# A change to a kernel

A Trainium2 kernel in Tile for eight cores. Each change is traced through the code before it is run; then its result is given, and at the end why.

## The inputs

From the reference program:

~~~python
D_MODEL = 2048
BATCH = 1
SEQ = 256
DEPTH = 1
CTX_LEN = 256
GRID_W = 64
N_BRANCH = 4
BRANCH_W = D_MODEL // N_BRANCH
GROUP_W = 128
N_GROUPS = BRANCH_W // GROUP_W
N_IN_SLICES = 8
IN_W = N_IN_SLICES * BRANCH_W
POOL_WINDOWS = (2, 4, 8, 16)
CHUNK = 128
CONV_W = 4
LRU_C = 8.0
NA_HEADS = N_GROUPS
NA_HEAD_DIM = GROUP_W
NA_WIN_R = 8
NA_WIN_C = 16
D_FF = -(-(8 * D_MODEL) // (3 * 256)) * 256
EPS = 1e-6
NEG_INF = -1e30
kernel_name = "hybrid_pool_sgu_rglru_natten_gated_merge"
_drawn_inputs = setup_float32
def setup_float32(seed: int = 0) -> dict:
    key = jax.random.key(0)
    ks = jax.random.split(key, 32)
    f32 = jnp.float32
    D = D_MODEL
    def nrm(k, shape, std):
        return jax.random.normal(k, shape, f32) * std
    a_c = jax.random.uniform(ks[21], (DEPTH, 2, BRANCH_W), f32, 0.9, 0.999)
    a_base = a_c ** (1.0 / LRU_C)
    return {
        "x": nrm(ks[0], (BATCH, SEQ, D), 1.0),
        "c": nrm(ks[1], (BATCH, D), 1.0),
        "ctx": nrm(ks[2], (BATCH, CTX_LEN, D), 1.0),
        "c_ctx": nrm(ks[3], (D,), 1.0),
        "w_mod": nrm(ks[4], (DEPTH, D, 6 * D), 0.5 * D ** -0.5),
        "b_mod": nrm(ks[5], (DEPTH, 6 * D), 0.02),
        "g_mix": 1.0 + nrm(ks[6], (DEPTH, D), 0.02),
        "g_ffn": 1.0 + nrm(ks[7], (DEPTH, D), 0.02),
        "g_final": 1.0 + nrm(ks[8], (D,), 0.02),
        "w_in": nrm(ks[9], (DEPTH, D, IN_W), D ** -0.5),
        "w_pool": nrm(ks[10], (DEPTH, N_GROUPS, GROUP_W, GROUP_W), GROUP_W ** -0.5),
        "pool_scale": 1.0 + nrm(ks[11], (DEPTH, BRANCH_W), 0.1),
        "gmlp_ln_g": 1.0 + nrm(ks[12], (DEPTH, BRANCH_W), 0.02),
        "w_sp": nrm(ks[13], (DEPTH, N_GROUPS, CHUNK, CHUNK), CHUNK ** -0.5),
        "b_sp": 1.0 + nrm(ks[14], (DEPTH, N_GROUPS, CHUNK), 0.1),
        "conv_w": nrm(ks[15], (DEPTH, CONV_W, BRANCH_W), CONV_W ** -0.5),
        "conv_b": nrm(ks[16], (DEPTH, BRANCH_W), 0.02),
        "w_rg": nrm(ks[17], (DEPTH, 2, N_GROUPS, GROUP_W, GROUP_W), GROUP_W ** -0.5),
        "b_rg": nrm(ks[18], (DEPTH, 2, BRANCH_W), 0.1),
        "w_ig": nrm(ks[19], (DEPTH, 2, N_GROUPS, GROUP_W, GROUP_W), GROUP_W ** -0.5),
        "b_ig": nrm(ks[20], (DEPTH, 2, BRANCH_W), 0.1),
        "lru_lam": jnp.log(a_base) - jnp.log1p(-a_base),
        "rpb": nrm(ks[22], (DEPTH, NA_HEADS, 2 * NA_WIN_R - 1, 2 * NA_WIN_C - 1), 0.1),
        "w_branch": nrm(ks[23], (DEPTH, N_BRANCH, BRANCH_W, D), BRANCH_W ** -0.5),
        "w_gate": nrm(ks[24], (DEPTH, D, N_BRANCH, D), D ** -0.5),
        "w_out": nrm(ks[25], (DEPTH, D, D), D ** -0.5),
        "w_ffn_gate": nrm(ks[26], (DEPTH, D, D_FF), D ** -0.5),
        "w_ffn_up": nrm(ks[27], (DEPTH, D, D_FF), D ** -0.5),
        "w_ffn_down": nrm(ks[28], (DEPTH, D_FF, D), D_FF ** -0.5),
    }
def setup_float32(seed=0):
    import zlib
    import numpy as np
    out = dict(_drawn_inputs(seed))
    spreads = {}
    factors = {'g_mix': 5.79,
     'g_ffn': 33.597,
     'g_final': 23.021,
     'pool_scale': 14.576,
     'gmlp_ln_g': 67.16,
     'b_sp': 14.015,
     'b_rg': 23.971,
     'b_ig': 20.673,
     'rpb': 200.0,
     'conv_b': 10.387}
    for name, (base, spread) in spreads.items():
        noise = np.random.default_rng([zlib.crc32(name.encode()), seed]).standard_normal(out[name].shape)
        drawn = base * np.exp(spread * noise) if base else spread * noise
        out[name] = __import__('jax').numpy.asarray(drawn.astype(out[name].dtype))
    for name, factor in factors.items():
        out[name] = (out[name] * factor).astype(out[name].dtype)
    return out
def setup_inputs():
    return {k: jnp.asarray(v).astype(jnp.bfloat16) for k, v in setup_float32(0).items()}
~~~

## The kernel

This version passes the check below. Parts that the changes do not touch are left out, as marked.

~~~python
from contextlib import ExitStack
from concourse import mybir
import concourse.bass as bass
AF = mybir.ActivationFunctionType
OP = mybir.AluOpType
BF = mybir.dt.bfloat16
F32 = mybir.dt.float32
ET = mybir.EngineType
AX = ("core_a", "core_b", "hbm")
GX = ("core_a", "core_b")
G8 = [list(range(8))]
EPS = 1e-6
NEG = -1e30
FB = 704
def input_shard_spec():
    return {
        "ctx": (None, AX, None),
        "w_gate": (None, None, None, AX),
        "w_branch": (None, None, None, AX),
        "w_out": (None, None, AX),
        "w_ffn_gate": (None, None, AX),
        "w_ffn_up": (None, None, AX),
# ... lines 23 to 37 left out
def kernel(tc, ins, outs):
    nc = tc.nc
    V, S, PE, PL, SP = nc.vector, nc.scalar, nc.tensor, nc.gpsimd, nc.sync
    es = ExitStack()
    with es:
        p1 = es.enter_context(tc.sbuf_pool(name="p1", bufs=1, reuse_waits="tile"))
        ring = es.enter_context(tc.sbuf_pool(name="ring", bufs=6))
        psp = es.enter_context(tc.psum_pool(name="psp", bufs=8))
        keep = late = fp = p1
        def bank(dt=F32):
            return psp.tile([128, 512] if dt == F32 else [128, 1024], dt, name="ps", tag="ps")
        hx = keep.tile([128, 8, 516], BF, name="hx")
        cx = keep.tile([128, 8, 512], BF, name="cx")
        m1g = keep.tile([128, 8, 4, 2], F32, name="m1g")
        m2g = keep.tile([128, 8, 4], F32, name="m2g")
        stg = keep.tile([128, 8, 4], F32, name="stg")
        ag = [keep.tile([128, 8, 6 + h, 128], BF, name=f"ag{h}") for h in range(2)]
        rx, rc = ag[0][:, :, 0:2, :].rearrange("p r a b -> p r (a b)"), ag[1][:, :, 5:7, :].rearrange("p r a b -> p r (a b)")
        yg = ag[1][:, :, 0:5, :].rearrange("p r a b -> p r (a b)")
        mgg = [hx[:, :, h * 256:h * 256 + 256].rearrange("p r (a b) -> p r a b", a=2) for h in range(2)]
        xg = [cx[:, :, h * 256:h * 256 + 256].rearrange("p r (a b) -> p r a b", a=2) for h in range(2)]
        fo0, fo = hx[:, :, 0:260], [cx[:, :, c * 130:c * 130 + 130] for c in range(2)]
        shared = [hx, cx, m1g, m2g, stg, *ag]
        cc = es.enter_context(tc.collective(replica_groups=G8, sems=21, shared_outs=[t[:] for t in shared]))
        incs = {}
        def send(i, dst, src, a2a=False):
            pat = "R p S f -> S p R f" if a2a else "R p f -> S p R f"
            if len(dst.shape) == 4:
                dst = dst.rearrange("p r a b -> p r (a b)")
            kw = {"rearrange": pat} if a2a else {"repeat": pat}
            incs[i] = (cc.remote_dma_broadcast_einops(dst, src, remote_sem=cc.sems[i], **kw), dst)
        def wait(i):
            inc, dst = incs[i]
            cc.wait_inc(cc.sems[i], inc, acquire=[dst])
# ... lines 72 to 75 left out
        xcn = ring.tile([128, 2, 2048], BF, name="rg", tag="rg")
        xc, xn = xcn[0:64, 0, :], xcn[0:64, 1, :]
        S.dma_start(out=xcn[32:64, 0, :], in_=ins["ctx"][0])
        vr1 = keep.tile([48, 128], BF, name="vr1")
        S.dma_start(out=vr1[0:16, :], in_=rows(ins["c"][0]))
        S.dma_start(out=vr1[16:32, :], in_=rows(ins["c_ctx"][:]))
        S.dma_start(out=vr1[32:48, :], in_=rows(ins["g_mix"][0]))
        ident = keep.tile([128, 128], BF, name="ident")
# ... lines 84 to 86 left out
        epst = keep.tile([128, 1], F32, name="epst")
        V.memset(epst[:], EPS)
        ones = keep.tile([128, 128], BF, name="ones")
        V.memset(ones[:], 1.0)
        tab = keep.tile([128, 3, 8], F32, name="tab")
# ... lines 92 to 96 left out
        cv = keep.tile([128, 3, 1], F32, name="cv")
        V.tensor_copy(cv[:], tab[:, :, bass.ds(pv, 1)])
        hw, hh, fl = cv[:, 0, :], cv[:, 1, :], cv[:, 2, :]
        vr2 = keep.tile([26, 128], BF, name="vr2")
        vr4 = keep.tile([8, 128], BF, name="vr4")
        vr3 = keep.tile([4, 128], BF, name="vr3")
        VC1 = keep.tile([128, 48], F32, name="VC1")
        VC2 = keep.tile([128, 38], F32, name="VC2")
        tiny = keep.tile([128, 2], F32, name="tiny")
        scr = keep.tile([1, 128], BF, name="scr")
        with tc.manual_schedule(engines={ET.PE, ET.SP, ET.Pool, ET.DVE, ET.Activation}):
            nthr = [0]
            def hold(ap):
                i = nthr[0]
                nthr[0] += 1
                SP.dma_start(out=scr[0:1, i * 2:i * 2 + 2], in_=ap[0:1, 0:2])
            hist = []
            def load(out, in_, probe, depth=3):
                if len(hist) >= depth and len(hist) % 2 == 0:
                    hold(hist[-depth])
                SP.dma_start(out=out, in_=in_)
                hist.append(probe)
            wgd = ins["w_gate"][0].rearrange("(k p) n c -> p k n c", p=128)
            gw = [ring.tile([128, 16, 256], BF, name="rg", tag="rg")]
# ... lines 121 to 125 left out
            for i in range(2):
                w = ring.tile([128, 8, 512], BF, name="rg", tag="rg")
# ... lines 128 to 134 left out
            T = st(1) * 1536 + st(2) * 512 + st(4) * 1536 + st(5) * 512 - st(7) * 1024
# ... lines 136 to 142 left out
            ss = keep.tile([64, 4], F32, name="ss")
            CUT = 1152
# ... lines 145 to 154 left out
            th32 = p1.tile([128, 32], F32, name="th32")
# ... lines 156 to 160 left out
            xs = p1.tile([128, 16, 32], BF, name="xs", tag="sel")
            cs_ = p1.tile([128, 16, 32], BF, name="cs_", tag="cs")
            V.tensor_copy(xs[:], pbv[:, :, 0, :])
            send(0, hx[:, :, 0:512], xs[:].rearrange("p a b -> p (a b)"))
            sc = keep.tile([128, 2, 16], BF, name="sc")
# ... lines 166 to 168 left out
            wf = p1.tile([128, 16, 2, FB], BF, name="wf")
            win_d = ins["w_in"][0].rearrange("(k p) c -> p k c", p=128)
            winw = wf[:].rearrange("p k u c -> p (k u c)")[:, 0:8192].rearrange("p (k c) -> p k c", k=16)
            def load_win(k0, k1):
                for c, off in ((0, offP), (256, offQ)):
                    SP.dma_start(out=winw[:, k0:k1, c:c + 256], in_=win_d[:, k0:k1, bass.ds(off, 256)])
            load_win(0, 4)
            m1 = p1.tile([128, 4, 2], F32, name="m1")
            negI = p1.tile([128, 128], BF, name="negI")
# ... lines 178 to 181 left out
            D = p1.tile([128, 2, 128], F32, name="D", tag="D")
            PL.iota(D[:], pattern=[[128, 2], [-1, 128]], base=0, channel_multiplier=1,
                    allow_small_or_imprecise_dtypes=True)
            tt = p1.tile([128, 128], F32, name="tt", tag="tt")
            PL.iota(tt[:], pattern=[[1, 128]], base=0, channel_multiplier=0, allow_small_or_imprecise_dtypes=True)
            zc = p1.tile([128, 2, 260], BF, name="zc", tag="zc")
# ... lines 188 to 206 left out
            xo = p1.tile([128, 2, 256], BF, name="xo", tag="lsum")
            SP.dma_start(out=xo[:], in_=ins["x"][0].rearrange("(t p) d -> p t d", p=128)[:, :, bass.ds(pd * 256, 256)])
            wpool = p1.tile([128, 128], BF, name="wpool")
            wsp = p1.tile([128, 128], BF, name="wsp")
            wrg = p1.tile([128, 128], BF, name="wrg")
            wig = p1.tile([128, 128], BF, name="wig")
            bspb = p1.tile([128, 128], BF, name="bspb")
            biasT = p1.tile([128, 4, 64], BF, name="biasT")
            def load256(view):
                w = ring.tile([128, 16, 256], BF, name="rg", tag="rg")
                for q in range(2):
                    load(w[:, q * 8:q * 8 + 8, :], view[:, q * 8:q * 8 + 8, :], w[0:1, q * 8, 0:16])
                return w
            wm = bank()
            for _ in range(7):
                PE.matmul(wm[:], ident[:], m1w[0][:, 0, :], start=True, stop=True)
            wait(0)
            wait(1)
            hT = p1.tile([128, 16, 256], BF, name="hT", tag="hT")
            cT = p1.tile([128, 16, 256], BF, name="cT", tag="cT")
            A1 = p1.tile([128, 2, 16], F32, name="A1")
            for s in range(2):
                V.scalar_tensor_tensor(A1[:, s, :].rearrange("p (a b) -> p a b", b=4), m1g[:, 4:8, :, s], 1.0,
                                       VC1[:, 32:48].rearrange("p (a b) -> p a b", b=4), op0=OP.add, op1=OP.mult)
            def modulate(s, ks):
                src, dst = ((hx, hT), (cx, cT))[s]
                for k in ks:
                    o_ = dst[:, k, :].rearrange("p (r t) -> p r t", r=8)
                    i_ = src[:, :, k * 32:k * 32 + 32]
                    bias = m1g[:, k // 4, k % 4, s:s + 1]
                    if k % 3 == 2 and (s == 0 or k > 8):
                        S.activation(o_, i_, AF.Identity, scale=A1[:, s, k:k + 1], bias=bias)
                    else:
                        V.tensor_scalar(o_, i_, A1[:, s, k:k + 1], bias, op0=OP.mult, op1=OP.add)
            modulate(0, range(16))
            S.copy(cs_[:], pbv[:, :, 1, :])
            send(2, cx[:], cs_[:].rearrange("p a b -> p (a b)"))
            wait(2)
            hold(cs_[0:1, 0, 0:16])
            SP.dma_start(out=gw[0][:, 8:16, :], in_=wgd[:, 8:16, 0, :])
# ... lines 247 to 252 left out
            hoff = p1.tile([128, 3], F32, name="hoff")
# ... lines 254 to 258 left out
            cnt = p1.tile([128, 128], F32, name="cnt", tag="cnt")
            rcn = p1.tile([128, 128], F32, name="rcn", tag="rcn")
            lo = p1.tile([128, 128], F32, name="lo", tag="lo")
# ... lines 262 to 265 left out
            bm = p1.tile([128, 2, 128], F32, name="bm", tag="bm")
            band = p1.tile([128, 2, 128], BF, name="band")
            be = p1.tile([128, 2, 128], F32, name="be", tag="be")
# ... lines 269 to 272 left out
            dg = p1.tile([128, 4, 128], BF, name="dg", tag="dg")
            for i in range(4):
                V.tensor_scalar(dg[:, i, :], ident[:], VC2[:, 24 + i:25 + i], None, op0=OP.mult)
            lk = p1.tile([128, 3], F32, name="lk")
# ... lines 277 to 286 left out
            sx = p1.tile([128, 2, 2, 2, 2, 128], BF, name="sx", tag="b4")
# ... lines 288 to 298 left out
            gw.append(ring.tile([128, 16, 256], BF, name="rg", tag="rg"))
# ... lines 300 to 306 left out
            st6 = p1.tile([128, 2, 6], F32, name="st6")
            mv = p1.tile([128, 2, 2], F32, name="mv")
# ... lines 309 to 320 left out
            gth = keep.tile([128, 2, 4, 256], BF, name="gth")
            gstate = [0, None]
            def fill(m):
                for _ in range(m):
                    i = gstate[0]
                    if i == 128:
                        return
                    n, cb, k = i // 32, i // 16 % 2, i % 16
                    if k == 0:
                        gstate[1] = bank()
                    PE.matmul(gstate[1][:, 0:256], gw[n][:, k, cb * 128:cb * 128 + 128], hT[:, k, :], start=k == 0, stop=k == 15)
                    if k == 15:
                        S.activation(gth[:, cb, n, :], gstate[1][:, 0:256], AF.Tanh, scale=0.5)
                    gstate[0] += 1
            wait(3)
            wait(15)
            bit = lambda e: nc.s_assert_within(e, 0, 3, skip_runtime_bounds_check_because="three times one bit of pid")
            g3 = bit((pv >> 2) * 3)
# ... lines 339 to 343 left out
            sel = p1.tile([128, 3, 2, 128], BF, name="sel", tag="sel")
            hv = p1.tile([128, 3, 128], BF, name="hv")
            uq = p1.tile([128, 256], BF, name="uq", tag="uq")
            cs = p1.tile([128, 3, 2, 128], BF, name="cs", tag="cs")
            stl = p1.tile([128, 2], F32, name="stl")
            sq = p1.tile([128, 2, 2, 2, 2, 128], BF, name="sq", tag="c4")
# ... lines 350 to 354 left out
            V.tensor_copy(sel[:].rearrange("p k t c -> p k (t c)"), rx[:, bass.ds(g3, 3), :])
            wait(5)
            hold(sq[0:1, 1, 1, 1, 1, 0:16])
            load(gw[2][:, 8:16, :], wgd[:, 8:16, 2, :], gw[2][0:1, 8, 0:16])
# ... lines 359 to 363 left out
            for i in range(2):
                w = ring.tile([128, 8, 512], BF, name="rg", tag="rg")
# ... lines 366 to 369 left out
            for i in range(2):
                S.copy(hv[:, i, :], rx[:, bass.ds(g0[2 * i], 1), bass.ds(hs, 128)].rearrange("p o c -> p (o c)"))
            S.copy(uq[:], rx[:, bass.ds(g0[1], 1), :].rearrange("p o c -> p (o c)"))
            S.activation(tiny[:, 1:2], epst[:], AF.Tanh)
            V.tensor_copy(stl[:], stg[:, 6, bass.ds(h2, 2)])
            V.tensor_scalar(hv[:, 2, :], rx[:, 6, bass.ds(hb, 128)], stl[:, 0:1], stl[:, 1:2], op0=OP.subtract, op1=OP.mult)
            kT = p1.tile([128, 512], BF, name="kT", tag="kT")
            qT = p1.tile([128, 128], BF, name="qT")
            zv = p1.tile([128, 512], BF, name="zv", tag="zv")
            wspT = p1.tile([128, 128], BF, name="wspT")
            uT = p1.tile([128, 128], BF, name="uT")
            gl = p1.tile([128, 256], BF, name="gl", tag="gl")
            glh = p1.tile([128, 2, 256], BF, name="glh")
            lg = p1.tile([128, 256], BF, name="lg", tag="lg")
            gq = p1.tile([128, 256], F32, name="gq")
            nmx = p1.tile([128, 3], F32, name="nmx")
            pr = p1.tile([128, 512], BF, name="pr", tag="pr")
            prT = p1.tile([128, 4, 128], BF, name="prT", tag="prT")
            ys = p1.tile([128, 640], BF, name="ys", tag="ys")
            sg = p1.tile([128, 128], F32, name="sg", tag="tt")
            po = p1.tile([128, 128], BF, name="po")
            lrA = p1.tile([128, 4, 512], F32, name="lrA", tag="cT")
            lrB = p1.tile([128, 4, 512], F32, name="lrB", tag="lrB")
            thr, thi, t2, aa = (lrA[:, i, :] for i in range(4))
            av, sqt, hf, hbk = (lrB[:, i, :] for i in range(4))
            X, C = slice(256, 512), slice(0, 256)
            def conv(s, w):
                for i in range(4):
                    PE.matmul(pz[:, w], dg[:, i, :], zc[:, s, i:i + 256], start=i == 0, stop=i == 3)
                S.activation(zv[:, w], pz[:, w], AF.Identity, bias=VC2[:, 28:29])
            def lru_gates(w):
                PE.matmul(pR[:, w], wrg[:], zv[:, w], start=True, stop=True)
                PE.matmul(pI[:, w], wig[:], zv[:, w], start=True, stop=True)
                S.activation(thr[:, w], pR[:, w], AF.Tanh, scale=0.5, bias=lk[:, 1:2])
                S.activation(av[:, w], thr[:, w], AF.Exp, scale=lk[:, 0:1], bias=lk[:, 0:1])
                S.activation(t2[:, w], thr[:, w], AF.Tanh, scale=lk[:, 0:1], bias=lk[:, 0:1])
                S.activation(thi[:, w], pI[:, w], AF.Tanh, scale=0.5, bias=lk[:, 2:3])
            def lru_v(w):
                V.tensor_tensor(aa[:, w], av[:, w], av[:, w], op=OP.mult)
                V.scalar_tensor_tensor(aa[:, w], aa[:, w], 1.0, t2[:, w], op0=OP.add, op1=OP.mult)
            fill(24)
            pz, pR, pI = bank(), bank(), bank()
            tX = bank(BF)
            for t in range(2):
                PE.transpose(tX[:, t * 128:t * 128 + 128], sel[:, 0, t, :], ident[:])
# ... lines 415 to 422 left out
            PE.transpose(tX[:, 896:1024], hv[:, 0, :], ident[:])
            tW = bank(BF)
            PE.transpose(tW[:, 0:128], wsp[:], ident[:])
            conv(1, X)
# ... lines 427 to 429 left out
            V.tensor_copy(uT[:], tX[:, 896:1024])
            V.tensor_copy(cs[:].rearrange("p k t c -> p k (t c)"), rc[:, bass.ds(g3, 3), :])
            fill(5)
            lru_gates(X)
            fill(1)
            tC = bank(BF)
            for t in range(2):
                PE.transpose(tC[:, t * 128:t * 128 + 128], cs[:, 0, t, :], ident[:])
            for t in range(2):
                PE.transpose(tC[:, 256 + t * 128:384 + t * 128], cs[:, 1, t, :], ident[:])
            V.tensor_tensor(gq[:], lg[:], lg[:], op=OP.mult)
            V.tensor_copy(zc[:, 0, 2:258], tC[:, 0:256])
            V.tensor_copy(kT[:, X], tC[:, 256:512])
            pG = bank()
            PE.matmul(pG[:, 0:128], hv[:, 2, :], wspT[:], start=True, stop=True)
            for t in range(2):
                PE.matmul(pG[:, 128:256], rx[:, 7, t * 128:t * 128 + 128], band[:, t, :], start=t == 0, stop=t == 1)
            conv(0, C)
            pS = bank()
            PE.matmul(pS[:], qT[:], kT[:], start=True, stop=False)
            PE.matmul(pS[:, 0:256], negI[:], biasT[:].rearrange("p j k -> p (j k)"), start=False, stop=True)
            fill(2)
            lru_v(X)
# ... lines 453 to 457 left out
            lru_v(C)
            S.activation(pr[:], pS[:], AF.Exp, bias=nmx[:, 0:1], accum_out=nmx[:, 1:2])
            S.activation(gq[:], gq[:], AF.Tanh, scale=0.7978845608028654)
            V.scalar_tensor_tensor(thi[:, C], thi[:, C], 1.0, zv[:, C], op0=OP.add, op1=OP.mult)
            for w in (C, X):
                S.activation(sqt[:, w], aa[:, w], AF.Sqrt, scale=-1.0)
            V.reciprocal(nmx[:, 2:3], nmx[:, 1:2])
            V.tensor_scalar(pr[:], pr[:], nmx[:, 2:3], None, op0=OP.mult)
# ... lines 466 to 469 left out
            fill(28)
            pP = bank(BF)
            for i in range(4):
                PE.transpose(pP[:, i * 128:i * 128 + 128], pr[:, i * 128:i * 128 + 128], ident[:])
            pY = bank()
            PE.matmul(pY[:, 128:256], wpool[:], po[:], start=True, stop=True)
            S.copy(prT[:].rearrange("p a b -> p (a b)"), pP[:, 0:512])
            S.activation(ys[:, 256:384], pY[:, 128:256], AF.Copy, scale=VC2[:, 32:33])
            V.scalar_tensor_tensor(thi[:, C], thi[:, C], 0.5, sqt[:, C], op0=OP.mult, op1=OP.mult)
            V.tensor_tensor_scan(hbk[:, 0:256][:, ::-1], av[:, 0:256][:, ::-1], thi[:, 0:256][:, ::-1], 0.0, op0=OP.mult, op1=OP.add)
# ... lines 480 to 484 left out
            for i in range(4):
                v_ = sel[:, 2, i, :] if i < 2 else cs[:, 2, i - 2, :]
                PE.matmul(pY[:, 0:128], v_, prT[:, i, :], start=i == 0, stop=i == 3)
            S.copy(ys[:, 0:128], pY[:, 0:128])
# ... lines 489 to 491 left out
            V.tensor_tensor(ys[:, 384:640], hf[:, X], hbk[:, X], op=OP.add)
            send(4, yg, ys[:])
            fgd = ins["w_ffn_gate"][0].rearrange("(k p) c -> p k c", p=128)
            fud = ins["w_ffn_up"][0].rearrange("(k p) c -> p k c", p=128)
            wfl = [(c, u, q) for c in ((0, 256), (256, 704)) for q in range(2) for u in range(2)]
            def load_wf(n, free=True):
                for _ in range(n):
                    (c0, c1), u, q = wfl.pop(0)
                    o_, i_ = wf[:, q * 8:q * 8 + 8, u, c0:c1], (fgd, fud)[u][:, q * 8:q * 8 + 8, c0:c1]
                    if free:
                        SP.dma_start(out=o_, in_=i_)
                    else:
                        load(o_, i_, wf[0:1, q * 8, u, c0:c0 + 16])
            hold(ys[0:1, 384:400])
            g1w = load256(wmod[:, :, bass.ds(pd * 256 + 4096, 256)])
            wo = load256(ins["w_out"][0].rearrange("(k p) c -> p k c", p=128))
            fill(128)
            xoT = keep.tile([128, 2, 256], BF, name="xoT")
            pb = bank(BF)
            for cb in range(2):
                for t in range(2):
                    PE.transpose(pb[:, cb * 256 + t * 128:cb * 256 + t * 128 + 128], xo[:, t, cb * 128:cb * 128 + 128], ident[:])
            S.copy(xoT[:].rearrange("p a b -> p (a b)"), pb[:, 0:512])
            lsum = p1.tile([128, 4, 256], BF, name="lsum", tag="lsum")
            ygv = yg.rearrange("p (g d) f -> p g d f", d=2)
            def merge(h):
                pmm = [bank(), bank()]
                for n in (0, 1, 3, 2):
                    for cb in range(2):
                        for g in range(4):
                            mov = {0: yg[:, 2 * g + h, 256:384], 1: yg[:, 2 * g + h, 128:256],
                                   3: yg[:, 2 * g + h, 0:128], 2: lsum[:, g, h * 128:h * 128 + 128]}[n]
                            PE.matmul(pmm[cb][:, n * 128:n * 128 + 128], wb[:, n * 4 + g, cb * 128:cb * 128 + 128], mov,
                                      start=g == 0, stop=g == 3)
                prod = p1.tile([128, 2, 4, 128], F32, name="prod", tag="b4")
                md = p1.tile([128, 2, 128], BF, name="md", tag=f"md{h}")
                for cb in range(2):
                    V.scalar_tensor_tensor(prod[:, cb], gth[:, cb, :, h * 128:h * 128 + 128], 1.0,
                                           pmm[cb][:].rearrange("p (n t) -> p n t", n=4), op0=OP.add, op1=OP.mult)
                V.tensor_tensor(prod[:, :, 0:2], prod[:, :, 0:2], prod[:, :, 2:4], op=OP.add)
                V.tensor_tensor(md[:], prod[:, :, 0], prod[:, :, 1], op=OP.add)
                send(6 + h, mgg[h], md[:].rearrange("p a b -> p (a b)"))
                hold(md[0:1, 0, 0:16])
                load_wf(1)
            wait(4)
            V.tensor_tensor(lsum[:], ygv[:, :, 0, 384:640], ygv[:, :, 1, 384:640], op=OP.add)
            merge(0)
            merge(1)
            pm2 = bank()
            for j in range(4):
                for k in range(16):
                    PE.matmul(pm2[:, j:j + 1], ssw[k // 8][:, k % 8, j * 128:j * 128 + 128], sc[:, 0, k:k + 1], start=k == 0, stop=k == 15)
            pv4 = bank(BF)
            PE.transpose(pv4[:, 0:8], vr4[:, :], ident[0:8, 0:8])
            V.tensor_copy(VC2[:, 16:24], pv4[:, 0:8])
            m2 = p1.tile([128, 4], F32, name="m2")
            V.scalar_tensor_tensor(m2[:], pm2[:, 0:4], 0.5, VC2[:, 16:20], op0=OP.mult, op1=OP.add)
            send(8, m2g[:], m2[:])
            pm1b = bank()
            for j in range(2):
                for k in range(16):
                    PE.matmul(pm1b[:, j:j + 1], g1w[:, k, j * 128:j * 128 + 128], sc[:, 0, k:k + 1], start=k == 0, stop=k == 15)
            gt1 = p1.tile([128, 2], F32, name="gt1")
            V.scalar_tensor_tensor(gt1[:], pm1b[:, 0:2], 0.5, VC2[:, 20:22], op0=OP.mult, op1=OP.add)
            V.tensor_scalar(gt1[:], gt1[:], 0.5, None, op0=OP.mult)
            xm = [p1.tile([128, 2, 128], BF, name=f"xm{h}") for h in range(2)]
            def outproj(h):
                pq = bank()
                for cb in range(2):
                    for kb in range(16):
                        PE.matmul(pq[:, cb * 128:cb * 128 + 128], wo[:, kb, cb * 128:cb * 128 + 128],
                                  mgg[h][:, kb // 2, kb % 2, :], start=kb == 0, stop=kb == 15)
                for cb in range(2):
                    V.scalar_tensor_tensor(xm[h][:, cb, :], pq[:, cb * 128:cb * 128 + 128], gt1[:, cb:cb + 1],
                                           xoT[:, cb, h * 128:h * 128 + 128], op0=OP.mult, op1=OP.add)
                send(9 + h, xg[h], xm[h][:].rearrange("p a b -> p (a b)"))
                hold(xm[h][0:1, 1, 0:16])
                load_wf(1)
            wait(6)
            wait(7)
            outproj(0)
            outproj(1)
            for i in (8, 9, 10):
                wait(i)
            m2f = m2g[:].rearrange("p a b -> p (a b)")
            A2 = p1.tile([128, 16], F32, name="A2")
            V.scalar_tensor_tensor(A2[:], m2f[:, 16:32], 1.0, VC2[:, 0:16], op0=OP.add, op1=OP.mult)
            load_wf(4, False)
            gfb = keep.tile([128, 256], BF, name="gfb")
            SP.dma_start(out=gfb[:], in_=ins["g_final"][bass.ds(pd * 256, 256)].partition_broadcast(128))
            wdt = [ring.tile([128, 16, 256], BF, name="rg", tag="rg") for _ in range(3)]
            wd5 = p1.tile([128, 4, 256], BF, name="wd5")
            fdd = ins["w_ffn_down"][0].rearrange("(r f) c -> r f c", f=FB)
            for r in range(8):
                i, o = divmod(r, 3)
                load(wdt[i][:, o * 5:o * 5 + 5, :], fdd[r, 0:640, :].rearrange("(j p) c -> p j c", p=128), wdt[i][0:1, o * 5, 0:16], 4)
            for e in range(2):
                SP.dma_start(out=wd5[e * 64:e * 64 + 64], in_=fdd[:, 640:704, :].rearrange("(r e) p c -> p r e c", e=2)[:, :, e, :])
            wft = p1.tile([128, 16, 2, 64], BF, name="wft", tag="hT")
            bgu = p1.tile([128, 12], F32, name="bgu")
            act = [p1.tile([128, 6, 128], BF, name=f"act{h}", tag=("lsum", "ys")[h]) for h in range(2)]
            xA = [p1.tile([128, 16, 130], BF, name=f"xA{h}", tag=t) for h, t in ((0, "lrB"), (1, "cT"))]
            rB = [p1.tile([128, 128], F32, name=f"rB{h}", tag=("tt", "cnt")[h]) for h in range(2)]
            sqr = [None, None]
            def ffn_in(h):
                V.tensor_copy(xA[h][:, :, 128:129], m2f[:, 0:16].unsqueeze(2))
                for k in range(16):
                    V.tensor_scalar(xA[h][:, k, 0:128], xg[h][:, k // 2, k % 2, :], A2[:, k:k + 1], None, op0=OP.mult)
                sqr[h] = p1.tile([128, 8, 256], BF, name="sqr", tag=("c4", "b4")[h])
                S.activation(sqr[h][:], xg[h].rearrange("p r a b -> p r (a b)"), AF.Square)
            pjk = {}
            def ffn_pair(j0, h, kh):
                if kh == 0:
                    for j in (j0, j0 + 1):
                        pjk[h, j] = bank()
                for k in range(kh * 8, kh * 8 + 8):
                    for j in (j0, j0 + 1):
                        for u in range(2):
                            PE.matmul(pjk[h, j][:, u * 256:u * 256 + 129], wf[:, k, u, j * 128:j * 128 + 128], xA[h][:, k, 0:129],
                                      start=k == 0 and u == 0, stop=k == 15 and u == 1)
            def row_scale(g):
                pr2 = bank()
                for k in range(16):
                    PE.matmul(pr2[:, 0:128], ones[:], sqr[g][:, k // 2, k % 2 * 128:k % 2 * 128 + 128], start=k == 0, stop=k == 15)
                S.activation(rB[g][:], pr2[:, 0:128], AF.Sqrt, scale=1.0 / 2048, bias=epst[:])
                V.reciprocal(rB[g][:], rB[g][:])
            def ffn_up(h, js):
                for j in js:
                    pp = pjk[h, j] if j < 4 else bank()
                    if j < 4:
                        pass
                    elif j < 5:
                        for u in range(2):
                            for k in range(16):
                                PE.matmul(pp[:, u * 256:u * 256 + 129], wf[:, k, u, j * 128:j * 128 + 128], xA[h][:, k, 0:129],
                                          start=k == 0, stop=k == 15)
                    else:
                        for k in range(16):
                            PE.matmul(pp[:, 0:129], wft[:, k].rearrange("p u c -> p (u c)"), xA[h][:, k, 0:129],
                                      start=k == 0, stop=k == 15)
                    t1 = p1.tile([128, 2, 128], F32, name="t1", tag=("D", "bm")[j % 2])
                    s1 = p1.tile([128, 128], F32, name="s1", tag=("rcn", "lo")[j % 2])
                    if j < 5:
                        ppv = pp[:].rearrange("p (u t) -> p u t", u=2)
                        if h == 0:
                            V.tensor_copy(bgu[:, 2 * j:2 * j + 2], ppv[:, :, 128])
                        V.tensor_tensor(t1[:], ppv[:, :, 0:128], rB[h][:].unsqueeze(1).broadcast_to([128, 2, 128]), op=OP.mult)
                        S.activation(s1[:], t1[:, 0], AF.Silu, bias=bgu[:, 2 * j:2 * j + 1])
                        V.scalar_tensor_tensor(act[h][:, j, :], t1[:, 1], bgu[:, 2 * j + 1:2 * j + 2], s1[:], op0=OP.add, op1=OP.mult)
                    else:
                        for u in range(2):
                            ps_ = slice(u * 64, u * 64 + 64)
                            if h == 0:
                                V.tensor_copy(bgu[0:64, 10 + u:11 + u], pp[ps_, 128:129])
                            V.tensor_tensor(t1[0:64, u], pp[ps_, 0:128], rB[h][ps_], op=OP.mult)
                        S.activation(s1[0:64], t1[0:64, 0], AF.Silu, bias=bgu[0:64, 10:11])
                        V.scalar_tensor_tensor(s1[0:64], t1[0:64, 1], bgu[0:64, 11:12], s1[0:64], op0=OP.add, op1=OP.mult)
                        V.tensor_scalar(act[h][0:64, 5, :], s1[0:64], hoff[0:64, 2:3], None, op0=OP.mult)
                        V.tensor_scalar(act[h][64:128, 5, :], s1[0:64], hh[0:64], None, op0=OP.mult)
            xmt, gtb = [], p1.tile([128, 256], F32, name="gtb", tag="zc")
            def residual_rows(h):
                pt = bank(BF)
                for cb in range(2):
                    PE.transpose(pt[:, cb * 128:cb * 128 + 128], xm[h][:, cb, :], ident[:])
                t = p1.tile([128, 256], BF, name="xmt", tag=("gl", "lg")[h])
                S.copy(t[:], pt[:, 0:256])
                xmt.append(t)
            ffn_in(0)
            ffn_in(1)
# ... lines 661 to 663 left out
            row_scale(1)
            def send_act(i, h, q):
                send(i, ag[h][:, :, q * 2:q * 2 + 2, :], act[h][:, q * 2:q * 2 + 2, :].rearrange("p a b -> p (a b)"))
                wait(i)
            def gt2_rows():
                pm3 = bank()
                for j in range(2):
                    for k in range(16):
                        PE.matmul(pm3[:, j:j + 1], g2w[:, k, j * 128:j * 128 + 128], sc[:, 0, k:k + 1], start=k == 0, stop=k == 15)
                g2c = p1.tile([128, 2], F32, name="g2c")
                gt2 = p1.tile([128, 2, 128], BF, name="gt2")
                V.scalar_tensor_tensor(g2c[:], pm3[:, 0:2], 0.5, VC2[:, 22:24], op0=OP.mult, op1=OP.add)
                V.tensor_copy(gt2[:], g2c[:].unsqueeze(2).broadcast_to([128, 2, 128]))
                return gt2
            for q in range(3):
                if q == 1:
                    ffn_pair(2, 0, 0)
                    ffn_pair(2, 1, 0)
                for h in range(2):
                    if q < 2:
                        ffn_pair(q * 2, h, 1)
                    ffn_up(h, range(q * 2, q * 2 + 2))
                    send_act((11, 12, 16, 17, 18, 19)[q * 2 + h], h, q)
                    if q == 0 and h == 1:
                        for u in range(2):
                            PL.tensor_copy(wft[:, :, u, :], wf[:, :, u, 640:704])
            hold(act[1][64:65, 5, 0:16])
            g2w = load256(wmod[:, :, bass.ds(pd * 256 + 10240, 256)])
            residual_rows(0)
            residual_rows(1)
            S.activation(tiny[:, 0:1], epst[:], AF.Sqrt)
            ob = ring.tile([128, 2, 8, 256], BF, name="rg", tag="rg")
            so = [p1.tile([128, 2, 130], BF, name=f"so{h}") for h in range(2)]
            sm = [p1.tile([128, 4], F32, name=f"sm{h}") for h in range(2)]
            tls = [None, None]
            def down_mm(h, cs):
                po_ = bank()
                o_ = po_[:, 0:cs.stop - cs.start]
                for r, j in [(r, j) for r in range(8) for j in range(4)] + [(r, 4) for r in range(8)]:
                    PE.matmul(o_, ag[h][:, r, j, :], wdt[r // 3][:, r % 3 * 5 + j, cs], start=r == 0 and j == 0, stop=False)
                for r in range(4):
                    PE.matmul(o_, tls[h][:, r, :], wd5[:, r, cs], start=False, stop=r == 3)
                return o_
            def tail_sum(h):
                tls[h] = p1.tile([128, 4, 128], BF, name="tl", tag=("pr", "prT")[h])
                agv = ag[h][:, :, 0:6, :].rearrange("p (r e) j t -> p r e j t", e=2)
                V.tensor_tensor(tls[h][:], agv[:, :, 0, 5, :], agv[:, :, 1, 5, :], op=OP.add)
            xn_ = [p1.tile([128, 256], F32, name="xn2", tag=("zv", "kT")[h]) for h in range(2)]
            jk_ = [p1.tile([128, 256], F32, name="jk", tag=("be", "dg")[h]) for h in range(2)]
            def finish_rows(h, c, po_, i):
                cs = slice(c * 128, c * 128 + 128)
                xn, jk = xn_[h][:, cs], jk_[h][:, cs]
                V.tensor_tensor(xn, po_, gtb[:, cs], op=OP.mult)
                V.tensor_tensor(xn, xn, xmt[h][:, cs], op=OP.add)
                S.activation(jk, xn, AF.Square, accum_out=sm[h][:, 2 + c:3 + c])
                V.tensor_tensor(so[h][:, c, 0:128], xn, gfb[:, cs], op=OP.mult)
                S.activation(so[h][:, c, 128:130], sm[h][:, 2 + c:3 + c].broadcast_to([128, 2]), AF.Copy, scale=0.5)
                if h == 1:
                    send(i, fo[c], so[h][:, c, :])
                    wait(i)
            def scale(h):
                f4 = fo0[:].rearrange("p r (c f) -> p r c f", c=2) if h == 0 else None
                parts = [f4[:, :, c, :] for c in range(2)] if h == 0 else fo
                for c in range(2):
                    V.tensor_reduce(sm[h][:, c:c + 1], parts[c][:, :, 128:130], axis=mybir.AxisListType.XY, op=OP.add)
                V.tensor_tensor(sm[h][:, 0:1], sm[h][:, 0:1], sm[h][:, 1:2], op=OP.add)
                S.activation(sm[h][:, 1:2], sm[h][:, 0:1], AF.Sqrt, scale=1.0 / 2048, bias=epst[:])
                V.reciprocal(sm[h][:, 1:2], sm[h][:, 1:2])
                obv = ob[:, h].rearrange("p r (c f) -> p r c f", c=2)
                for q in range(2):
                    rs_ = slice(q * 4, q * 4 + 4)
                    V.tensor_scalar(obv[:, rs_, 0, :], parts[0][:, rs_, 0:128], sm[h][:, 1:2], None, op0=OP.mult)
                    if q == 0:
                        V.tensor_scalar(obv[:, rs_, 1, :], parts[1][:, rs_, 0:128], sm[h][:, 1:2], None, op0=OP.mult)
                    else:
                        S.activation(obv[:, rs_, 1, :], parts[1][:, rs_, 0:128], AF.Copy, scale=sm[h][:, 1:2])
                    SP.dma_start(out=outs[0][0, h * 128:h * 128 + 128, q * 1024:q * 1024 + 1024], in_=ob[:, h, rs_, :].rearrange("p a b -> p (a b)"))
            tail_sum(0)
            pd0 = down_mm(0, slice(0, 256))
            tail_sum(1)
            pd1 = [down_mm(1, slice(0, 128))]
            gt2 = gt2_rows()
            pgt = bank()
            for cb in range(2):
                PE.matmul(pgt[:, cb * 128:cb * 128 + 128], gt2[:, cb, :], ident[:], start=True, stop=True)
            S.copy(gtb[:], pgt[:, 0:256])
            pd1.append(down_mm(1, slice(128, 256)))
            for c in range(2):
                finish_rows(0, c, pd0[:, c * 128:c * 128 + 128], 13)
            send(13, fo0[:], so[0][:].rearrange("p c f -> p (c f)"))
            wait(13)
            finish_rows(1, 0, pd1[0], 14)
            finish_rows(1, 1, pd1[1], 20)
            hold(so[1][0:1, 1, 128:130])
            scale(0)
            scale(1)
~~~

## The check

Each version is built for the chip and then run in the instruction-level simulator with its race detector on. The run must end, and the outputs must be finite and agree with the reference within bounds. A version can fail by a data race, a semaphore race, a deadlock, NaN or inf, wrong values, a read of memory that it has not written, or a refusal by the build. The simulator fills memory that was never written with NaN and refuses most reads of bytes that still belong to an earlier tile. Tile gives a tile its slot at its first write; tiles of one tag take their slots in the order in which the code first writes them, while other ready work may be reordered; a deadlock over slots is found when the kernel is built.

## Change 1, to the kernel above

~~~diff
--- before.py
+++ after.py
@@ -504,7 +504,10 @@
                         load(o_, i_, wf[0:1, q * 8, u, c0:c0 + 16])
             hold(ys[0:1, 384:400])
             g1w = load256(wmod[:, :, bass.ds(pd * 256 + 4096, 256)])
-            wo = load256(ins["w_out"][0].rearrange("(k p) c -> p k c", p=128))
+            wo = ring.tile([128, 16, 256], BF, name="rg", tag="rg")
+            def load_wo(q):
+                load(wo[:, q * 8:q * 8 + 8, :], ins["w_out"][0].rearrange("(k p) c -> p k c", p=128)[:, q * 8:q * 8 + 8, :], wo[0:1, q * 8, 0:16])
+            load_wo(0)
             fill(128)
             xoT = keep.tile([128, 2, 256], BF, name="xoT")
             pb = bank(BF)
@@ -531,12 +534,13 @@
                 V.tensor_tensor(prod[:, :, 0:2], prod[:, :, 0:2], prod[:, :, 2:4], op=OP.add)
                 V.tensor_tensor(md[:], prod[:, :, 0], prod[:, :, 1], op=OP.add)
                 send(6 + h, mgg[h], md[:].rearrange("p a b -> p (a b)"))
-                hold(md[0:1, 0, 0:16])
-                load_wf(1)
+                if h == 0:
+                    hold(md[0:1, 0, 0:16])
+                    load_wo(1)
+                    load_wf(1)
             wait(4)
             V.tensor_tensor(lsum[:], ygv[:, :, 0, 384:640], ygv[:, :, 1, 384:640], op=OP.add)
             merge(0)
-            merge(1)
             pm2 = bank()
             for j in range(4):
                 for k in range(16):
@@ -554,13 +558,15 @@
             gt1 = p1.tile([128, 2], F32, name="gt1")
             V.scalar_tensor_tensor(gt1[:], pm1b[:, 0:2], 0.5, VC2[:, 20:22], op0=OP.mult, op1=OP.add)
             V.tensor_scalar(gt1[:], gt1[:], 0.5, None, op0=OP.mult)
+            merge(1)
             xm = [p1.tile([128, 2, 128], BF, name=f"xm{h}") for h in range(2)]
             def outproj(h):
                 pq = bank()
-                for cb in range(2):
-                    for kb in range(16):
-                        PE.matmul(pq[:, cb * 128:cb * 128 + 128], wo[:, kb, cb * 128:cb * 128 + 128],
-                                  mgg[h][:, kb // 2, kb % 2, :], start=kb == 0, stop=kb == 15)
+                for q in range(2):
+                    for cb in range(2):
+                        for kb in range(q * 8, q * 8 + 8):
+                            PE.matmul(pq[:, cb * 128:cb * 128 + 128], wo[:, kb, cb * 128:cb * 128 + 128],
+                                      mgg[h][:, kb // 2, kb % 2, :], start=kb == 0 and cb == 0, stop=kb == 15 and cb == 1)
                 for cb in range(2):
                     V.scalar_tensor_tensor(xm[h][:, cb, :], pq[:, cb * 128:cb * 128 + 128], gt1[:, cb:cb + 1],
                                            xoT[:, cb, h * 128:h * 128 + 128], op0=OP.mult, op1=OP.add)
@@ -604,9 +610,9 @@
                 if kh == 0:
                     for j in (j0, j0 + 1):
                         pjk[h, j] = bank()
-                for k in range(kh * 8, kh * 8 + 8):
-                    for j in (j0, j0 + 1):
-                        for u in range(2):
+                for u in range(2):
+                    for k in range(kh * 8, kh * 8 + 8):
+                        for j in (j0, j0 + 1):
                             PE.matmul(pjk[h, j][:, u * 256:u * 256 + 129], wf[:, k, u, j * 128:j * 128 + 128], xA[h][:, k, 0:129],
                                       start=k == 0 and u == 0, stop=k == 15 and u == 1)
             def row_scale(g):
@@ -684,11 +690,12 @@
                         ffn_pair(q * 2, h, 1)
                     ffn_up(h, range(q * 2, q * 2 + 2))
                     send_act((11, 12, 16, 17, 18, 19)[q * 2 + h], h, q)
+                    if q == 2 and h == 0:
+                        hold(act[0][64:65, 5, 0:16])
+                        g2w = load256(wmod[:, :, bass.ds(pd * 256 + 10240, 256)])
                     if q == 0 and h == 1:
                         for u in range(2):
                             PL.tensor_copy(wft[:, :, u, :], wf[:, :, u, 640:704])
-            hold(act[1][64:65, 5, 0:16])
-            g2w = load256(wmod[:, :, bass.ds(pd * 256 + 10240, 256)])
             residual_rows(0)
             residual_rows(1)
             S.activation(tiny[:, 0:1], epst[:], AF.Sqrt)
@@ -696,31 +703,41 @@
             so = [p1.tile([128, 2, 130], BF, name=f"so{h}") for h in range(2)]
             sm = [p1.tile([128, 4], F32, name=f"sm{h}") for h in range(2)]
             tls = [None, None]
-            def down_mm(h, cs):
-                po_ = bank()
-                o_ = po_[:, 0:cs.stop - cs.start]
-                for r, j in [(r, j) for r in range(8) for j in range(4)] + [(r, 4) for r in range(8)]:
-                    PE.matmul(o_, ag[h][:, r, j, :], wdt[r // 3][:, r % 3 * 5 + j, cs], start=r == 0 and j == 0, stop=False)
+            V.memset(so[0][:, 1, 128:130], 0.0)
+            def down_a(h, cs):
+                o_ = bank()[:, 0:cs.stop - cs.start]
+                for r in range(8):
+                    for j in range(4):
+                        PE.matmul(o_, ag[h][:, r, j, :], wdt[r // 3][:, r % 3 * 5 + j, cs], start=r == 0 and j == 0, stop=False)
+                return o_
+            def down_b(h, cs, o_):
+                for r in range(8):
+                    PE.matmul(o_, ag[h][:, r, 4, :], wdt[r // 3][:, r % 3 * 5 + 4, cs], start=False, stop=False)
                 for r in range(4):
                     PE.matmul(o_, tls[h][:, r, :], wd5[:, r, cs], start=False, stop=r == 3)
-                return o_
             def tail_sum(h):
                 tls[h] = p1.tile([128, 4, 128], BF, name="tl", tag=("pr", "prT")[h])
                 agv = ag[h][:, :, 0:6, :].rearrange("p (r e) j t -> p r e j t", e=2)
                 V.tensor_tensor(tls[h][:], agv[:, :, 0, 5, :], agv[:, :, 1, 5, :], op=OP.add)
             xn_ = [p1.tile([128, 256], F32, name="xn2", tag=("zv", "kT")[h]) for h in range(2)]
             jk_ = [p1.tile([128, 256], F32, name="jk", tag=("be", "dg")[h]) for h in range(2)]
-            def finish_rows(h, c, po_, i):
+            def finish_wide(po_):
+                xn, jk = xn_[0][:], jk_[0][:]
+                V.tensor_tensor(xn, po_, gtb[:], op=OP.mult)
+                V.tensor_tensor(xn, xn, xmt[0][:], op=OP.add)
+                S.activation(jk, xn, AF.Square, accum_out=sm[0][:, 2:3])
+                V.tensor_tensor(so[0][:, :, 0:128], xn.rearrange("p (c f) -> p c f", c=2), gfb[:].rearrange("p (c f) -> p c f", c=2), op=OP.mult)
+                S.activation(so[0][:, 0, 128:130], sm[0][:, 2:3].broadcast_to([128, 2]), AF.Copy, scale=0.5)
+            def finish_rows(c, po_, i):
                 cs = slice(c * 128, c * 128 + 128)
-                xn, jk = xn_[h][:, cs], jk_[h][:, cs]
+                xn, jk = xn_[1][:, cs], jk_[1][:, cs]
                 V.tensor_tensor(xn, po_, gtb[:, cs], op=OP.mult)
-                V.tensor_tensor(xn, xn, xmt[h][:, cs], op=OP.add)
-                S.activation(jk, xn, AF.Square, accum_out=sm[h][:, 2 + c:3 + c])
-                V.tensor_tensor(so[h][:, c, 0:128], xn, gfb[:, cs], op=OP.mult)
-                S.activation(so[h][:, c, 128:130], sm[h][:, 2 + c:3 + c].broadcast_to([128, 2]), AF.Copy, scale=0.5)
-                if h == 1:
-                    send(i, fo[c], so[h][:, c, :])
-                    wait(i)
+                V.tensor_tensor(xn, xn, xmt[1][:, cs], op=OP.add)
+                S.activation(jk, xn, AF.Square, accum_out=sm[1][:, 2 + c:3 + c])
+                V.tensor_tensor(so[1][:, c, 0:128], xn, gfb[:, cs], op=OP.mult)
+                S.activation(so[1][:, c, 128:130], sm[1][:, 2 + c:3 + c].broadcast_to([128, 2]), AF.Copy, scale=0.5)
+                send(i, fo[c], so[1][:, c, :])
+                wait(i)
             def scale(h):
                 f4 = fo0[:].rearrange("p r (c f) -> p r c f", c=2) if h == 0 else None
                 parts = [f4[:, :, c, :] for c in range(2)] if h == 0 else fo
@@ -738,22 +755,25 @@
                     else:
                         S.activation(obv[:, rs_, 1, :], parts[1][:, rs_, 0:128], AF.Copy, scale=sm[h][:, 1:2])
                     SP.dma_start(out=outs[0][0, h * 128:h * 128 + 128, q * 1024:q * 1024 + 1024], in_=ob[:, h, rs_, :].rearrange("p a b -> p (a b)"))
+            C0, C1 = slice(0, 128), slice(128, 256)
+            pd0 = down_a(0, slice(0, 256))
             tail_sum(0)
-            pd0 = down_mm(0, slice(0, 256))
-            tail_sum(1)
-            pd1 = [down_mm(1, slice(0, 128))]
+            down_b(0, slice(0, 256), pd0)
+            pd1 = [down_a(1, C0)]
             gt2 = gt2_rows()
             pgt = bank()
+            pd1.append(down_a(1, C1))
             for cb in range(2):
                 PE.matmul(pgt[:, cb * 128:cb * 128 + 128], gt2[:, cb, :], ident[:], start=True, stop=True)
             S.copy(gtb[:], pgt[:, 0:256])
-            pd1.append(down_mm(1, slice(128, 256)))
-            for c in range(2):
-                finish_rows(0, c, pd0[:, c * 128:c * 128 + 128], 13)
+            tail_sum(1)
+            down_b(1, C0, pd1[0])
+            down_b(1, C1, pd1[1])
+            finish_wide(pd0)
             send(13, fo0[:], so[0][:].rearrange("p c f -> p (c f)"))
             wait(13)
-            finish_rows(1, 0, pd1[0], 14)
-            finish_rows(1, 1, pd1[1], 20)
+            finish_rows(0, pd1[0], 14)
+            finish_rows(1, pd1[1], 20)
             hold(so[1][0:1, 1, 128:130])
             scale(0)
             scale(1)
~~~

### Trace

1. The diff, hunk by hunk.
   - `wo`: `load256` becomes `ring.tile` plus `load_wo(q)`; half 0 is loaded in the old place.
   - `merge`: `hold`, `load_wo(1)` and `load_wf(1)` now sit under `if h == 0`. `merge(1)` moves below `gt1`.
   - `outproj`: loops become q, cb, kb; `start` and `stop` are set once per bank `pq`.
   - `ffn_pair`: u becomes the outer loop; banks `pjk`.
   - `g2w`: the load moves into q=2, h=0, behind a hold on `act[0]`.
   - Down projection: `down_mm` splits into `down_a` and `down_b`; there is a new memset on `so[0]`, and `finish_wide` handles h=0.
   - Tail: the calls are reordered; semaphores 13, 14 and 20 are kept.

2. `wo`: is each half written before `outproj` reads it? `load_wo(0)` writes k 0..7 and `load_wo(1)`, in `merge(0)`, writes k 8..15. `outproj` is called after both. `hold(md[0:1, 0, 0:16])` makes SP wait for `md` of half 0, which needs `lsum`, `wb`, `gth` and semaphore 4, and none of these needs the second half of `wo`. There is no cycle, and the ring order of first writes is unchanged (g1w, wo, then wdt). `load` appends two probes, as `load256` did.

3. `merge`: do the weight loads still add up? `wfl` is built from 2 column ranges × 2 values of q × 2 of u, so it has 8 entries:
   0 (0:256, q0, u0), 1 (0:256, q0, u1), 2 (0:256, q1, u0), 3 (0:256, q1, u1), 4 (256:704, q0, u0), 5 (256:704, q0, u1), 6 (256:704, q1, u0), 7 (256:704, q1, u1).
   `load_wf(n)` pops n from the front. Before the change the pops are merge(0) 1, merge(1) 1, outproj(0) 1, outproj(1) 1 and `load_wf(4, False)` 4, which is 8 in all. After it, merge(1) pops none: 1 + 0 + 1 + 1 + 4 = 7. The diff leaves the `load_wf(1)` in `outproj` and the `load_wf(4, False)` as they were. Entry 7 is never popped.

4. Could left-out lines take entry 7? `wfl` is created after lines 489 to 491; the only left-out lines after it are 661 to 663, which the diff does not alter. In the passing version the printed calls already empty the list, so a further pop there would raise on `wfl.pop(0)`. The hunk offset of +6 at `ffn_pair` equals the growth of the earlier hunks, so the line count did not otherwise change in between. Entry 7 stays unloaded.

5. Which bytes does that leave, and does another writer cover them? They are `wf[:, 8:16, 1, 256:704]`. The other user of this tile is `winw`, the first 8192 elements of the flattened `(k u c)`. One k takes 2 × 704 = 1408 elements, and 8192 / 1408 = 5.8, so `winw` ends within k = 5. Rows k 8..15 start at element 11264 and are not reached. `wf` has its own default tag, so no earlier `wf` tile supplies data. These bytes have no writer.

6. Are they read? With the loop traced: `ffn_pair(0, h, 1)` reads columns 0:256, all loaded (entries 0 to 3). At q=0, h=1, `PL.tensor_copy(wft[:, :, u, :], wf[:, :, u, 640:704])` with u=1 covers k 8..15, columns 640:704, inside the missing block. At q=1, `ffn_pair(2, 0, 0)` reads k 0..7 only; `ffn_pair(2, 0, 1)` with u=1, k=8, j=2 reads `wf[:, 8, 1, 256:384]`, also missing. At q=2, j=4 reads 512:640 and j=5 reads `wft`. The first read of unwritten bytes is the Pool copy or that matmul, whichever runs sooner. It is independent of schedule, since no write exists.

7. `outproj` accumulation: does one `start` serve two column ranges? At q=0, cb=0, kb=0 it clears the bank's bits and writes columns 0:128. At cb=1, kb=0, no start, the bits of 128:256 are clear, so the matmul overwrites. At q=1 both ranges add, and the last is cb=1, kb=15. The Trainium skill, on PSUM, states that a matmul without `first_mm` overwrites where the bit is clear and adds where it is set. Sound.

8. `ffn_pair`: kh=0 issues u=0, k 0..7 for both j (a start at k=0 in each of the two banks), then u=1, k 0..7 in columns 256:385, with bits clear at k=0. kh=1 adds u=0 then u=1, k 8..15; the stop falls last. The clear precedes all of u=1, so the reorder is right for numbers, apart from step 6's operand.

9. `merge(1)` moved: `send(8)` now comes before `send(7)`, but each uses its own semaphore and destination (`m2g` against `mgg[1]`), and waits 6, 7, 8 remain ahead of their readers. `prod` shares tag `b4`, with merge(0)'s reads earlier in code order. Nothing breaks.

10. `g2w`: `hold(act[0][64:65, 5, 0:16])` reads bytes written by `ffn_up(0, range(4, 6))` just above. In ring order g1w, wo, wdt ×3, g2w, the new tile takes the sixth place, so it needs a slot that g1w, wo or one of the tiles before g1w, in part left out, has released; `ob` then needs another such slot. The order of first writes is the same as before, and the readers of g1w, wo and the tiles before g1w all stand before the new position, so the earlier position adds no wait on a later reader.

11. Down projection: `pd0` has one bank with start at r=0, j=0, then `down_b` adds r 0..7 at j=4 and the tails, with stop at r=3. `pd1[0]`, `pm3`, `pgt` and `pd1[1]` use other banks, so their starts clear nothing of it. `tail_sum(h)` precedes each `down_b` reader of `tls[h]`. `finish_wide` puts half of the 256-column sum into `so[0][:, 0, 128:130]`; the memset supplies zeros in the other pair. `scale(0)` adds 2 × half + 0 per core, the same total as before.

12. Weighing: the other rearrangements hold. The missing eighth `load_wf` is certain on every schedule: bytes of `wf` at k 8..15, u=1, columns 256:704 are read without ever having been written. Left to run on, the NaN fill would reach `act` and the outputs, but the read of unwritten memory comes first. The forecast is a failure as an uninitialised read, with NaN as the nearest alternative label.

Verdict before the run: it reads memory that it has not written, or goes out of bounds (chance of passing: 2 in 100).

### Result

The version read memory that it had not written, or went out of bounds.

~~~text
concourse.bass_interp.WorkerFailure: Worker process crashed during simulation: 1 (exit code 1), 2 (exit code 1), 3 (exit code 1), 4 (exit code 1), 5 (exit code 1), 6 (exit code 1), 7 (exit code 1), 8 (exit code 1)
Worker 1 raised RuntimeError: Attempt to read data for sbuf tensor wf_213 (id: 35) accessed memory that's partially uninitialized
(The other workers' errors are in this exception's `raised`, and on stderr.)
~~~

## Trying a fix

Step 3 found it: seven of eight pieces are popped, so entry 7 leaves `wf[:, 8:16, 1, 256:704]` unwritten, the message's partially uninitialized `wf_213`. The repair supplies the eighth pop in `merge(0)`, leaving `merge(1)` free of loads as the change wants.

~~~diff
--- before.py
+++ after.py
@@ -538,5 +538,5 @@
                     hold(md[0:1, 0, 0:16])
                     load_wo(1)
-                    load_wf(1)
+                    load_wf(2)
             wait(4)
             V.tensor_tensor(lsum[:], ygv[:, :, 0, 384:640], ygv[:, :, 1, 384:640], op=OP.add)
~~~

The pops become 2 + 0 + 1 + 1 + 4 = 8, so every piece of `wf` is written before the Pool copy and the matmuls read it. The extra piece is entry 1, a direct SP load that changes neither `hist` nor the number of holds and needs no new space. The remaining risk is a fault hidden by the first, in the reordered ring loads, the sends or the down projection, where the printed order appears sound. Chance of passing: 88 in 100.

The patched version passed the check.

The run confirms the count: with an eighth pop, the check passes with the other hunks in place, though none was tested alone and the patched version was not run on a chip. It is a cure, since the missing weights now arrive. It gives up no part of the change: entry 1 follows entry 0 behind the hold on `md` of half 0. Moving the one `load_wf(1)` out of the `if` in `merge`, in place of the patch, would also restore eight; that was not run.

## Why change 1 failed

The rule that decides the case is that every byte that an ordinary copy or matmul reads needs a writer; it comes from the check. Before the change, the pop in `merge(1)` protected these lines, because it let `load_wf(4, False)` reach the end of `wfl`. A chip would be harmed too by the code's own arithmetic: it would multiply by whatever those bytes held (not run).

The trace in hindsight. Step 3 decided it, and steps 5 and 6 followed the leftover entry to unwritten bytes and two candidate readers. Steps 3, 5 and 6 hold. The patched version passes with the other rearrangements in place, which settles the doubts of steps 2 and 7 to 11 for the simulator. Step 10 rested partly on left-out lines for the tiles before `g1w`. Step 4 bounded the unseen lines by `wfl.pop(0)` on an empty list. No second fault was named.

To carry over. When a change moves or conditions a call that pops work from a shared list, recount the pops over all remaining calls against the list's length, then follow any entry left over to its readers.
